# A change to a kernel

A Trainium2 kernel in Tile. Each change is traced through the code before it is run; then its result is given, and at the end why.

## The inputs

From the reference program:

~~~python
D_MODEL = 1024
BATCH = 1
SEQ = 256
DEPTH = 2
CHUNK = 64
N_META = 16
N_EVEN = (DEPTH + 1) // 2
N_ODD = DEPTH // 2
EPS = 1e-6
D_FF = 4 * D_MODEL
HG_HEADS = 4
HG_K = 128
HG_V = (D_MODEL // 2) // HG_HEADS
HG_KW = HG_HEADS * HG_K
HG_VW = HG_HEADS * HG_V
MLA_HEADS = 4
NOPE = 128
ROPE = 64
V_DIM = (D_MODEL // 2) // MLA_HEADS
QK_DIM = NOPE + ROPE
Q_RANK = 256
KV_RANK = 256
ROPE_THETA = 10000.0
Q_BLOCK = 128
IN_SPLITS = (HG_KW, 2 * HG_KW, 2 * HG_KW + HG_VW, 2 * HG_KW + 2 * HG_VW,
             2 * HG_KW + 2 * HG_VW + Q_RANK, 2 * HG_KW + 2 * HG_VW + Q_RANK + KV_RANK)
IN_COLS = 2 * HG_KW + 2 * HG_VW + Q_RANK + KV_RANK + ROPE
POOL_WINDOWS = (2, 4, 8, 16)
POOL_GROUPS = len(POOL_WINDOWS)
POOL_G = D_MODEL // POOL_GROUPS
N_A_LAYERS = DEPTH // 2
N_B_LAYERS = DEPTH - N_A_LAYERS
CONV_WIDTH = 3
N_HEADS = 8
HEAD_DIM = D_MODEL // (2 * N_HEADS)
V_HEAD_DIM = 2 * HEAD_DIM
QK_WIDTH = N_HEADS * 2 * HEAD_DIM
V_WIDTH = N_HEADS * V_HEAD_DIM
PLE_DIM = 256
def setup_inputs(seed=0):
    out = dict(first_inputs(seed))
    for name, value in second_inputs(seed + 1).items():
        if name != "x":
            out[name + "_2"] = value
    return out
def setup_inputs(seed=0):
    import zlib
    import numpy as np
    out = dict(_drawn_inputs(seed))
    spreads = {}
    factors = {'mlp_norm': 8.31,
     'hgrn_out_norm': 33.159,
     'mla_q_a_norm': 8.0,
     'mla_kv_a_norm': 8.0,
     'q_norm': 8.0,
     'k_norm': 8.0,
     'g_pre_ple_2': 41.216,
     'g_subln_2': 171.904,
     'pool_scale': 18.729,
     'g_pre_mix_2': 6.242,
     'g_post_mix_2': 36.174,
     'g_pre_ffn_2': 17.832,
     'g_post_ffn_2': 38.2,
     'g_post_ple_2': 38.679,
     'g_kv_2': 8.0,
     'rel_bias_2': 7.839,
     'diff_lambda_2': 4.13}
    for name, (base, spread) in spreads.items():
        noise = np.random.default_rng([zlib.crc32(name.encode()), seed]).standard_normal(out[name].shape)
        drawn = base * np.exp(spread * noise) if base else spread * noise
        out[name] = __import__('jax').numpy.asarray(drawn.astype(out[name].dtype))
    for name, factor in factors.items():
        out[name] = (out[name] * factor).astype(out[name].dtype)
    return out
~~~

## The kernel

This version passes the check below. Parts that the changes do not touch are left out, as marked.

~~~python
from contextlib import ExitStack
import math
import numpy as np
import concourse.bass as bass
import concourse.tile as tile
from concourse import mybir
from concourse._compat import with_exitstack
F32 = mybir.dt.float32
F32R = mybir.dt.float32r
I32 = mybir.dt.int32
AF = mybir.ActivationFunctionType
ALU = mybir.AluOpType
AX = mybir.AxisListType
PSUM = mybir.MemoryType.PSUM if hasattr(mybir, "MemoryType") else bass.MemoryType.PSUM
P = 128
D = 1024
KB = D // P
NM = 16
L = 272
FF = 4096
FF2 = 2816
NF2 = FF2 // P
EPS = 1e-6
NEG = -1.0e30
LAMBDA_INIT = 0.8 - 0.6 * math.exp(-0.3 * 1)
HP = 600
FFN_ORDER = [4, 0, 5, 1, 6, 2, 7, 3] + list(range(8, NF2))
SC_ORDER = (3, 0, 4, 1, 2, 5, 6, 7)
SC_FIRST = ((0, 1), (0, 2), (0, 0), (1, 1), (1, 2), (1, 0), (2, 1), (2, 2))
LEVELS = (32, 16, 8, 4, 2, 1)
def _blk(w, k, m):
    return w[k * P:(k + 1) * P, m * P:(m + 1) * P]
def _swap(w):
    half = w.shape[-1] // 2
    return np.concatenate([w[..., half:], w[..., :half]], axis=-1)
def _in_tile(w, t):
    if t == "kr":
        kr = w[:, 2560:2624]
        cols = np.concatenate([_swap(kr), kr], axis=1)
    else:
        c0 = {"q": 0, "f": 512, "v": 1024, "g": 1536, "cq": 2048, "ckv": 2304}[t[:-1]] + P * int(t[-1])
        cols = w[:, c0:c0 + P]
    return np.concatenate([_blk(cols, k, 0) for k in range(KB)], axis=1)
def _up(w, m):
    return np.concatenate([_blk(w, k, m) for k in range(KB)], axis=1)
def _q_up(w, pair):
    out = []
    for h in (2 * pair, 2 * pair + 1):
        c = w[:, 192 * h:192 * h + 192]
        rope = c[:, P:192]
        r2 = np.concatenate([_swap(rope), rope], axis=1)
        out += [_blk(c, 0, 0), _blk(c, 1, 0), _blk(r2, 0, 0), _blk(r2, 1, 0)]
    return np.concatenate(out, axis=1)
def _kv_k(w):
    return np.concatenate([_blk(w, k, 2 * h) for h in range(4) for k in range(2)], axis=1)
def _kv_v(w):
    v = np.concatenate([w[:, 256 * h + P:256 * h + 256] for h in range(4)], axis=1)
    return np.concatenate([v[:P], v[P:]], axis=1)
def _rows(w, k):
    return w[k * P:(k + 1) * P]
ORDER = ("L16 cq ckv kr Q0 L32 L8 K0 K1 RK Q1 KR L2 L1 v2 kd RQ v0 vv v3 v1 L4 S0 eb vt S2 st H1 S1 g2 g1 H0 g0 g3").split()
ON_POOL = (5, 7, 9, 11, 12, 13, 16, 23, 25, 28, 29, 30, 31, 32)
SEG_IN = {"cq": ["cq0", "cq1"], "ckv": ["ckv0", "ckv1"], "kr": ["kr"], **{f"{a}{j}": [f"{a}{j}"] for j in range(4) for a in "vg"}}
def weight_plan():
    plan = []
    def add(key, fn):
        plan.append((key, fn))
    def ins(ts):
        for t in ts:
            add(("in", t), lambda a, t=t: _in_tile(a["w_in"][0], t))
# ... lines 71 to 93 left out
    def proj(i):
        for k in range(2):
            add(("proj", i, k), lambda a, i=i, k=k: _rows(a["w_ple_proj_2"][i], k))
# ... lines 97 to 102 left out
    def ffn(i):
        for k in range(KB):
            add(("ffu", i, k), lambda a, k=k: np.concatenate(
                [_rows(a["w_ffn_up_2"][i], k)[:, 0:512], _rows(a["w_ffn_up_2"][i], k)[:, FF2:FF2 + 512]], axis=1))
        for f in range(4, NF2):
            add(("gate", i, f), lambda a, f=f: _up(a["w_ffn_up_2"][i], f))
            add(("upp", i, f), lambda a, f=f: _up(a["w_ffn_up_2"][i], NF2 + f))
        for k in range(NF2):
            add(("ffd", i, k), lambda a, k=k: _rows(a["w_ffn_down_2"][i], k))
        for k in range(KB):
            add(("pleg", i, k), lambda a, k=k: _rows(a["w_ple_gate_2"][i], k))
# ... lines 114 to 130 left out
    ffn(1)
    return plan
def _fm(v):
    v = np.asarray(v)
    return v.reshape(-1, P).T
COLS = {}
def pack_cols(a):
    out, off = [], 0
    def add(name, m):
        nonlocal off
        m = np.asarray(m)
        COLS[name] = (off, m.shape[1])
        out.append(m)
        off += m.shape[1]
    def rope(g):
        r = g[P:]
        return np.concatenate([_swap(r), r])[:, None]
    for i in range(2):
        add(f"mix_norm{i}", _fm(a["mix_norm"][i]))
# ... lines 150 to 153 left out
    add("kva", _fm(a["mla_kv_a_norm"][0]))
    add("qn", np.asarray(a["q_norm"][0])[:P, None])
    add("qr", rope(np.asarray(a["q_norm"][0])))
    add("kn", np.asarray(a["k_norm"][0])[:P, None])
    add("kr", rope(np.asarray(a["k_norm"][0])))
    add("pscale", _fm(a["pool_scale"][0]))
# ... lines 160 to 162 left out
            add(f"fc{i}_{t}", _fm(a["w_ffn_conv_2"][i, t]))
    return np.ascontiguousarray(np.concatenate(out, axis=1))
ROWS = ["g_pre_mix_2", "g_post_mix_2", "g_pre_ffn_2", "g_post_ffn_2", "g_pre_ple_2", "g_post_ple_2"]
def pack_rows(a):
    rows = [np.asarray(a[n])[i] for n in ROWS for i in range(2)] + [np.asarray(a["g_kv_2"])]
    return np.ascontiguousarray(np.stack(rows))
def row_of(name, i=0):
    return 12 if name == "g_kv_2" else 2 * ROWS.index(name) + i
def const_tables():
    s = np.arange(P)[:, None]
    t = np.arange(P)[None, :]
    parts, where, off = [], {}, 0
    def add(name, m):
        nonlocal off
        where[name] = (off, m.shape[1])
        parts.append(m.astype(np.float32))
        off += m.shape[1]
    add("eye", s == t)
    add("rope_rows", (s >= 64) & (t >= 0))
    add("fold", s % 64 == t)
    add("mask0", s == t)
    for m in LEVELS:
        add(f"mask{m}", (s // 64 == t // 64) & (s // (2 * m) == t // (2 * m)) & (s % (2 * m) < m) & (t % (2 * m) >= m))
    half = 32
    inv = 10000.0 ** (-np.arange(half, dtype=np.float32) / np.float32(half))
    ang = np.arange(L, dtype=np.float32)[None, :] * inv.astype(np.float32)[:, None]
    cos, sin = np.cos(ang), np.sin(ang)
    add("cs", np.concatenate([-sin, sin, cos, cos], axis=0))
    add("anti", s + t == P - 1)
    return np.ascontiguousarray(np.concatenate(parts, axis=1)), where
def bucket_table():
    dist = np.arange(256)
    ratio = np.maximum(dist, 1).astype(np.float32) / np.float32(16)
    large = 16 + (np.log(ratio).astype(np.float32) / np.float32(math.log(128 / 16)) * np.float32(16)).astype(np.int32)
    large = np.minimum(large, 31)
    bucket = np.where(dist < 16, dist, large)
    hot = np.zeros((33, 384), np.float32)
    for e in range(383):
        d = 255 - e
        hot[bucket[d] if d >= 0 else 32, e] = 1.0
    hot[32, 383] = 1.0
    return hot
CONSTS, CWHERE = const_tables()
NCONST = CONSTS.shape[1] - P
@with_exitstack
def tile_forward(ctx: ExitStack, tc: tile.TileContext, wts, hT_in, pT_in, cols_in, rows_in, gsub_in, lam_in,
                 relb_in, consts_in, hot_in, out, dbg=None, stop=None):
    nc = tc.nc
    V, S, G, T = nc.vector, nc.scalar, nc.gpsimd, nc.tensor
    plan = [k for k, _ in weight_plan()]
    const = ctx.enter_context(tc.tile_pool(name="const", bufs=1, reuse_waits="tile"))
    dram = ctx.enter_context(tc.tile_pool(name="dram", bufs=1, space=bass.MemoryType.DRAM))
    banks = {}
    def psum_pool(stack, name, nmm, nsm, nacc):
        banks["pool"] = stack.enter_context(
            tc.tile_pool(name=name, bufs=1, space=bass.MemoryType.PSUM, reuse_waits="tile"))
        banks["n"] = {"mm": nmm, "sm": nsm, "acc": nacc}
    def ps(name="mm", tag="mm"):
        return banks["pool"].tile([P, 512], F32, tag=tag, name=name, bufs=banks["n"][tag])
    def sm(name="sm"):
        return ps(name, "sm")
    cols = const.tile([P, cols_in.shape[1]], F32, name="cols")
    eye = const.tile([P, P], F32, name="eye")
    eps = const.tile([P, 1], F32, name="eps")
    V.memset(eps, EPS)
    mhalf = const.tile([P, 12], F32, name="mhalf")
    V.memset(mhalf, -0.5)
    def col(name, j=0, n=1):
        o = COLS[name][0] + j
        return cols[:, o:o + n]
    rawp = ctx.enter_context(tc.tile_pool(name="rawp", bufs=4))
    splitA = ctx.enter_context(tc.tile_pool(name="splitA", bufs=5))
    FIRST = 2
    class Stream:
        def __init__(self):
            self.parts, self.raw = {}, {}
            self.done = self.used = self.loaded = 0
            self.wide = None
            self.cap = len(plan)
            self.cuts = {0: (slice(0, 512), slice(512, 1024))}
            self.between = lambda c: None
            self.limit = max(i for i, k in enumerate(plan) if k[0] == "out") + 1 + FIRST
            self.ahead = 4
        def widen(self, pool):
            self.wide, self.first, self.limit, self.ahead = pool, self.limit, len(plan), 6
        def load(self, upto):
            while self.loaded < min(upto, self.limit):
                n = self.loaded
                src = self.raw[n] = rawp.tile([P, 1024], F32, tag="raw", name="raw")
                for c in self.cuts.get(n, (slice(0, 1024),)):
                    nc.sync.dma_start(src[:, c], wts[n][:, c])
                    self.between(c.stop)
                self.loaded += 1
        def emit(self, upto):
            while self.done < min(upto, self.limit, self.cap):
                n = self.done
                self.load(n + 1)
                src = self.raw.pop(n)
                pool = splitA if self.wide is None or (n - self.first) % 8 >= 3 else self.wide
                hi = pool.tile([P, 1024], F32R, tag="hi", name="hi")
                lo = pool.tile([P, 1024], F32R, tag="lo", name="lo")
                for c in self.cuts.get(n, (slice(0, 1024),)):
                    S.activation(hi[:, c], src[:, c], AF.Copy)
                    (G if n in ON_POOL else V).tensor_tensor(lo[:, c], src[:, c], hi[:, c].bitcast(F32), ALU.subtract)
                self.parts[n] = (hi, lo)
                self.done += 1
            if self.cap < len(plan):
                self.load(min(upto, self.done + 4))
        def get(self, *key):
            n = self.used
            assert plan[n] == key, (plan[n], key)
            self.used += 1
            self.emit(n + 1 + self.ahead)
            return self.parts.pop(n)
    ws = Stream()
    def mm3(o, wh, wl, xh, xl, start, stop):
        T.matmul(o, wh, xh, start=start, stop=False)
        T.matmul(o, wh, xl, start=False, stop=False)
        T.matmul(o, wl, xh, start=False, stop=stop)
    def mm3a(o, xh, xl, wh, wl, start, stop):
        T.matmul(o, xh, wh, start=start, stop=False)
        T.matmul(o, xh, wl, start=False, stop=False)
        return T.matmul(o, xl, wh, start=False, stop=stop)
    def split(hi, lo, src, eng=V):
        ins = S.activation(hi, src, AF.Copy)
        return ins, eng.tensor_tensor(lo, src, hi.bitcast(F32), ALU.subtract)
    TG = ((0, NM), (NM, NM + P), (NM + P, L))
    blk1 = ExitStack()
    main1 = blk1.enter_context(tc.tile_pool(name="main1", bufs=1, reuse_waits="tile"))
    h = main1.tile([P, KB, L], F32, name="h")
    uh = main1.tile([P, KB, L], F32R, name="uh")
    ul = main1.tile([P, KB, L], F32R, name="ul")
    R2 = main1.tile([P, L], F32, name="R2")
    mixs = ExitStack()
    ps1 = ExitStack()
    psum_pool(ps1, "ps1", 2, 6, 0)
    nc.sync.dma_start(cols, cols_in)
    nc.sync.dma_start(h[:, 0:2, :], hT_in[:, 0:2, :])
    ws.between = lambda c: c == 512 and nc.sync.dma_start(h[:, 2:4, :], hT_in[:, 2:4, :])
    ws.emit(1)
    ws.between = lambda c: None
    nc.sync.dma_start(h[:, 4:8, :], hT_in[:, 4:8, :])
    ws.emit(4)
    S.preload_act_table_set("natural_log_exp_and_others")
    ctabp = mixs.enter_context(tc.tile_pool(name="ctab", bufs=1, reuse_waits="tile"))
    ctab = ctabp.tile([P, NCONST], F32, name="ctab")
    nc.sync.dma_start(ctab, consts_in[:, 0:NCONST])
    V.tensor_copy(eye, ctab[:, CWHERE["eye"][0]:CWHERE["eye"][0] + P])
    def ct(name):
        o, n = CWHERE[name]
        return ctab[:, o:o + n]
    ones = const.tile([P, P], F32, name="ones")
    V.memset(ones, 1.0)
    zero = const.tile([P, 1], F32, name="zero")
    V.memset(zero, 0.0)
    def rstd_exp(o, src, n):
        S.activation(o, src, AF.Ln, bias=eps, scale=1.0 / n)
        S.activation(o, o, AF.Exp, scale=-0.5)
    mx = mixs.enter_context(tc.tile_pool(name="mx", bufs=1, reuse_waits="tile"))
    def T4(name, dt=F32):
        return mx.tile([P, 4 * L], dt, tag="T4", name=name, bufs=13)
    def row1(name, tag="row", bufs=4):
        return mx.tile([P, L], F32, tag=tag, name=name, bufs=bufs)
    def row(name):
        return rowp.tile([P, L], F32, tag="row", name=name, bufs=4)
    rowp = mx
    def v4(t):
        return t.rearrange("p (h t) -> p h t", h=4)
    def hs(t, j, n=1):
        return t[:, j * L:(j + n) * L]
    def hg_split(m, gname, t0=0):
        S.activation(uh[:, m, t0:], h[:, m, t0:], AF.Copy, scale=col(gname, m))
        V.scalar_tensor_tensor(ul[:, m, t0:], h[:, m, t0:], col(gname, m), uh[:, m, t0:].bitcast(F32), ALU.mult, ALU.subtract)
    smask = T4("smask")
    G.memset(smask, 1.0)
    G.memset(v4(smask)[:, :, 0:1], 0.0)
    G.memset(v4(smask)[:, :, NM:L].rearrange("p h (n g) -> p h n g", g=64)[:, :, :, 0:1], 0.0)
    pss = sm("pss")
    for k in range(KB):
        hg_split(k, "mix_norm0")
    def in_gemm(t):
        wh, wl = ws.get("in", t)
        o = ps("z" + t, "sm" if t[0] == "f" else "mm")
        for k in range(KB):
            mm3(o[:, :L], wh[:, k * P:(k + 1) * P], wl[:, k * P:(k + 1) * P], uh[:, k, :], ul[:, k, :], k == 0, k == KB - 1)
        return o[:, :L]
    zf = [in_gemm(f"f{j}") for j in range(3)]
    sqs = [T4("sq0"), T4("sq0")]
    for i in range(2):
        S.activation(sqs[i], h[:, 4 * i:4 * i + 4, :].rearrange("p k t -> p (k t)"), AF.Square)
    V.tensor_tensor(sqs[0], sqs[0], sqs[1], ALU.add)
    V.tensor_tensor(hs(sqs[0], 0, 2), hs(sqs[0], 0, 2), hs(sqs[0], 2, 2), ALU.add)
    for k in range(2):
        T.matmul(pss[:, :L], ones, hs(sqs[0], k), start=k == 0, stop=k == 1)
    r0 = mx.tile([P, L], F32, name="r0")
    rstd_exp(r0, pss[:, :L], D)
    def in_tile(t, dst):
        V.tensor_tensor(dst, in_gemm(t), r0, ALU.mult)
    lbw = mx.tile([P, 4], F32, name="lbw")
    lbs = mx.tile([P, 4], F32, name="lbs")
    lb = mx.tile([P, 4], F32, name="lb")
    l1m = mx.tile([P, 4], F32, name="l1m")
    V.tensor_tensor(lbw, col("lb", 0, 4), col("lb", 0, 4), ALU.subtract)
    S.activation(lbw, lbw, AF.Exp)
    V.reciprocal(lbs, lbw)
    V.tensor_tensor(lbw, lbw, lbs, ALU.mult)
    V.tensor_tensor(lb, lbw, lbw, ALU.subtract)
    S.activation(l1m, lb, AF.Ln, bias=1.0, scale=-1.0)
    kT, Ab, Eg = T4("kT"), T4("Ab"), T4("Eg")
    b = T4("b")
    for pair in range(2):
        F, A, E, B_ = (hs(t, 2 * pair, 2) for t in (kT, Ab, Eg, b))
        for j in range(2):
            V.tensor_tensor(hs(kT, 2 * pair + j), zf[2 * pair + j] if 2 * pair + j < 3 else in_gemm("f3"), r0, ALU.mult)
        S.activation(A, F, AF.Abs)
        S.activation(A, A, AF.Exp, scale=-1.0)
        S.activation(A, A, AF.Ln, bias=1.0)
        V.scalar_tensor_tensor(A, F, 0.0, A, ALU.min, ALU.subtract)
        V.tensor_scalar(E, F, -1.0, 80.0, ALU.mult, ALU.min)
        S.activation(E, E, AF.Exp)
        for j in range(2 * pair, 2 * pair + 2):
# ... lines 384 to 394 left out
    att = [mx.tile([n, 4, n], F32, name=f"att{i}") for i, n in enumerate((NM, P, P))]
# ... lines 396 to 400 left out
            def right(t):
                return t if m == 0 else t.rearrange("p (b g) -> p b g", g=2 * m)[:, :, m:2 * m]
# ... lines 403 to 414 left out
    def level(m):
        X = T4("X")
        QK = T4("QK")
        if m >= 16:
            def parts(t):
                w = v4(t)[:, :, NM:L].rearrange("p h (n g) -> p h n g", g=2 * m)
                return w[:, :, :, 0:m], w[:, :, :, m:2 * m], w[:, :, :, m - 1:m]
        else:
            def parts(t):
                w = t.rearrange("p (n g) -> p n g", g=2 * m)
                return w[:, :, 0:m], w[:, :, m:2 * m], w[:, :, m - 1:m]
# ... lines 426 to 457 left out
    krs = mx.tile([P, L], F32, name="krs")
    krr = mx.tile([P, L], F32, name="krr")
    def rotary_key():
        in_tile("kr", krz)
        S.activation(krs, krz, AF.Square)
        V.scalar_tensor_tensor(krm, krz, col("kr"), ct("cs"), ALU.mult, ALU.mult)
        pf = sm("pf")
        T.matmul(pf[:, :L], ct("fold"), krm, start=True, stop=True)
        S.activation(krr, pf[:, :L], AF.Copy)
# ... lines 467 to 469 left out
    QN, QR, KN, KR, RK, RQ = [], [], [], [], [], []
    rqk = mx.tile([P, 24], F32, name="rqk")
    def heads_rstd(sq, scale, bias, c0):
        pq = sm("prq")
        for hd in range(4):
            for gi, (a0, a1) in enumerate(TG):
                c = 3 * hd + gi
                T.matmul(pq[:, c:c + 1], sq[:, hd * L + a0:hd * L + a0 + P], ones[:, 0:1], start=True, stop=True)
        r = rqk[:, c0:c0 + 12]
        V.tensor_scalar(r, pq[:, 0:12], scale, bias, ALU.mult, ALU.add)
        G.tensor_tensor(r, r, mhalf, ALU.pow)
        return [r[:, 3 * hd:3 * hd + 3] for hd in range(4)]
# ... lines 482 to 498 left out
    def query_heads(i):
# ... lines 500 to 504 left out
        for hd in (2 * i, 2 * i + 1):
# ... lines 506 to 521 left out
            t = mx.tile([P, L], F32, name=f"QR{hd}")
            S.activation(t, pf[:, :L], AF.Copy)
            QR.append(t)
    def scaled_keys():
        for hd in range(4):
            pr = sm("prk")
            for gi, (a0, a1) in enumerate(TG):
                n = a1 - a0
                T.matmul(pr[:, a0:a1], RK[hd][:, gi:gi + 1].to_broadcast([P, P]), eye[:, 0:n], start=True, stop=True)
            V.tensor_tensor(KN[hd], pr[:, :L], KN[hd], ALU.mult)
            t = mx.tile([P, L], F32, name=f"KR{hd}")
            V.tensor_tensor(t, pr[:, :L], krr, ALU.mult)
            KR.append(t)
    vatt = []
    def values():
        ch, cl = lat["ckv"]
        wvh, wvl = ws.get("kvv", 0)
        for gi, (a0, a1) in enumerate(TG):
            o = sm("pvv")
            for k in range(2):
                mm3a(o, ch[:, k, a0:a0 + P], cl[:, k, a0:a0 + P], wvh[:, k * 512:(k + 1) * 512], wvl[:, k * 512:(k + 1) * 512],
                     k == 0, k == 1)
            t = mx.tile([P, 512], F32, name=f"vatt{gi}")
            S.activation(t, o, AF.Copy)
            vatt.append(t)
    ptm = mx.tile([P, 512], F32, name="ptm")
    G.memset(ptm, 0.0)
    def softmax_group(gi):
# ... lines 550 to 554 left out
        mxv = mx.tile([n, 4], F32, tag="mxv", name="mxv", bufs=2)
        smv = mx.tile([n, 4], F32, tag="smv", name="smv", bufs=2)
# ... lines 557 to 568 left out
        for hd in heads:
            V.tensor_scalar(prv[:, hd, :], prv[:, hd, :], smv[:, hd:hd + 1], None, ALU.mult)
            pt = sm("ptr")
            for ki in range(gi + 1):
# ... lines 573 to 589 left out
    def to_tokens(src, name):
        res = []
        for gi, (a0, a1) in enumerate(TG):
            n = a1 - a0
            pt = sm("pt")
            for j in range(4):
                T.transpose(pt[0:n, j * P:(j + 1) * P], src[:, j * L + a0:j * L + a1], eye)
            d = mx.tile([n, 512], F32, name=f"{name}{gi}")
            S.activation(d, pt[0:n, :], AF.Copy)
            res.append(d)
        return res
    tok = {}
    eb, kd, qe = T4("eb"), T4("kd"), T4("qe")
    elast = mx.tile([P, 4, 4], F32, name="elast")
    def decay():
        S.activation(eb, b, AF.Exp)
        G.tensor_tensor(qe, q, eb, ALU.mult)
        V.tensor_copy(elast.unsqueeze(3), v4(eb)[:, :, NM:L].rearrange("p h (n g) -> p h n g", g=64)[:, :, :, 63:64])
    def decayed_keys():
        bm, br = v4(b)[:, :, 0:NM], v4(b)[:, :, NM:L].rearrange("p h (n g) -> p h n g", g=64)
        V.tensor_tensor(v4(kd)[:, :, 0:NM], bm[:, :, NM - 1:NM].to_broadcast([P, 4, NM]), bm, ALU.subtract)
        V.tensor_tensor(v4(kd)[:, :, NM:L].rearrange("p h (n g) -> p h n g", g=64),
                        br[:, :, :, 63:64].to_broadcast([P, 4, 4, 64]), br, ALU.subtract)
        S.activation(kd, kd, AF.Exp)
        G.tensor_tensor(kd, kd, kT, ALU.mult)
        tok["k"] = to_tokens(kd, "ktok")
    states = [None]
    def state(gi, p0, cn):
        pst = sm("pst")
# ... lines 619 to 622 left out
        ns = mx.tile([P, 512], F32, tag="st", name="st", bufs=3)
        if st is None:
            S.activation(ns, pst, AF.Copy)
        else:
            for hd in range(4):
                V.scalar_tensor_tensor(ns[:, hd * P:(hd + 1) * P], st[:, hd * P:(hd + 1) * P],
                                       elast[:, hd, len(states) - 2:len(states) - 1], pst[:, hd * P:(hd + 1) * P],
                                       ALU.mult, ALU.add)
        states.append(ns)
    def all_states():
        for c in ((0, 0, NM), (1, 0, 64), (1, 64, 64), (2, 0, 64)):
            state(*c)
    on = T4("on")
    def linear_group(gi):
# ... lines 637 to 655 left out
        yield
    ea = [None, (T4("eah", F32R), T4("eal", F32R))]
    soft = {}
    def run(gen):
        for _ in gen:
            pass
    def scores_2():
        soft[2] = softmax_group(2)
        next(soft[2])
    seg = {"cq": lambda: latent("cq", "qa"), "ckv": lambda: latent("ckv", "kva"), "kr": rotary_key,
           "KR": scaled_keys, "RK": lambda: RK.extend(heads_rstd(lat["sqk"], 1.0 / 192, EPS, 12)), "RQ": lambda: RQ.extend(heads_rstd(lat["sqq"], 1.0, 192.0 * EPS, 0)),
           "vv": values, "vt": lambda: tok.update(v=to_tokens(vT, "vtok")), "eb": decay, "kd": decayed_keys, "st": all_states, "S2": scores_2}
    for i in range(2):
# ... lines 669 to 682 left out
    next(lin)
    done = next(soft[2])
    with tc.issue_after(done.ins):
        silu = S.activation(sg, sg, AF.Silu)
    with tc.issue_after(silu.ins):
# ... lines 688 to 693 left out
    class SumSq:
        def __init__(self, t0, tag="mm"):
            self.o = ps("pssq", tag)
            self.t0, self.n = t0, 0
        def add(self, m):
            if self.n == 0:
                sq = self.sum = rowp.tile([P, L], F32, tag="sqsum", name="sqsum", bufs=1)
            else:
                sq = row("sqh")
            S.activation(sq[:, self.t0:], h[:, m, self.t0:], AF.Square)
            self.n += 1
            if 1 < self.n < KB:
                G.tensor_tensor(self.sum[:, self.t0:], self.sum[:, self.t0:], sq[:, self.t0:], ALU.add)
            self.sq = sq
        def total(self):
            for i, t in enumerate((self.sum, self.sq)):
                T.matmul(self.o[:, self.t0:L], ones, t[:, self.t0:], start=i == 0, stop=i == 1)
            return self.o[:, :L]
# ... lines 712 to 746 left out
    splitB = ctx.enter_context(tc.tile_pool(name="splitB", bufs=3, side="right", reuse_waits="tile"))
    ws.widen(splitB)
    xp = ctx.enter_context(tc.tile_pool(name="xp", bufs=1, side="right", reuse_waits="tile"))
    x = [xp.tile([P, D], F32, name=f"x{t}") for t in range(2)]
    def gain(name, i=0):
        g = xp.tile([P, D], F32, tag="gain", name="gain", bufs=2)
        nc.sync.dma_start(g, rows_in[row_of(name, i)].partition_broadcast(P))
        return g
    tmp1 = blk1.enter_context(tc.tile_pool(name="tmp1", bufs=1, reuse_waits="tile"))
    rowp = tmp1
    def open_hidden(name):
        st = ExitStack()
        pool = st.enter_context(tc.tile_pool(name=name, bufs=1, reuse_waits="tile"))
        return st, [[pool.tile([P, 8, L], F32R, name=f"a{c}{i}") for i in range(4)] for c in "hl"]
    hid, (ah, al) = open_hidden("hid0")
    def relu_sq(o, m, t0):
        t = tmp1.tile([P, L], F32, tag="rl", name="rl", bufs=3)
        S.activation(t[:, t0:], o[:, t0:L], AF.Relu)
        S.activation(t[:, t0:], t[:, t0:], AF.Square)
        split(ah[m // 8][:, m % 8, t0:], al[m // 8][:, m % 8, t0:], t[:, t0:])
    def up_gemm(i, m, t0):
        wh, wl = ws.get(f"up{i}", m)
        o = ps("pup")
        for k in range(KB):
            mm3(o[:, t0:L], wh[:, k * P:(k + 1) * P], wl[:, k * P:(k + 1) * P], uh[:, k, t0:], ul[:, k, t0:], k == 0, k == KB - 1)
        relu_sq(o, m, t0)
    def split_p(raw, parts):
        split(parts[:, 0:512], parts[:, 512:1024], raw)
        return [parts[:, 512 * j:512 * j + 512].rearrange("p (k t) -> p k t", k=2) for j in range(2)]
    biasD = dram.tile([KB, 384], F32, name="biasD")
    def bias_rows():
        relb = xp.tile([33, KB], F32, name="relb")
        V.memset(relb[32:33, :], NEG)
        nc.gpsimd.dma_start(relb[0:32, :], relb_in)
        hot = tmp1.tile([33, 384], F32, tag="hot", name="hot", bufs=1)
        nc.gpsimd.dma_start(hot, hot_in)
        pe = ps("pbias")
        T.matmul(pe[0:KB, 0:384], relb, hot, start=True, stop=True)
        evec = tmp1.tile([KB, 384], F32, tag="hot", name="evec", bufs=1)
        S.activation(evec, pe[0:KB, 0:384], AF.Copy)
        nc.gpsimd.dma_start(biasD, evec)
    nlam = xp.tile([P, 1], F32, name="nlam")
    def minus_lambda():
        lv = xp.tile([1, 256], F32, name="lv")
        nc.gpsimd.dma_start(lv, lam_in)
        lp = xp.tile([1, 2, 64], F32, name="lp")
        lvv = lv.rearrange("p (a b c) -> p a b c", a=2, b=2)
        V.tensor_tensor(lp, lvv[:, :, 0, :], lvv[:, :, 1, :], ALU.mult)
        ls = xp.tile([1, 2], F32, name="ls")
        V.tensor_reduce(ls, lp, AX.X, ALU.add)
        S.activation(ls, ls, AF.Exp)
        l1 = xp.tile([1, 2], F32, name="l1")
# ... lines 799 to 813 left out
    praw = xp.tile([P, D], F32, tag="gain", name="pin", bufs=2)
    for i in range(2):
        nc.gpsimd.dma_start(praw[:, i * 512:(i + 1) * 512], pT_in[i].rearrange("p k t -> p (k t)"))
    p0 = split_p(praw[:, 0:512], xp.tile([P, D], F32R, tag="gain", name="pin", bufs=2))
    ss = None
    for m in range(KB):
        o = ps("pdn")
# ... lines 821 to 825 left out
        t = tmp1.tile([P, L], F32, tag="rl", name="dn", bufs=3)
        V.tensor_tensor(t, o[:, :L], R2, ALU.mult)
        V.tensor_tensor(h[:, m, :], h[:, m, :], t, ALU.add)
        if ss is None:
            ss = SumSq(0)
        ss.add(m)
# ... lines 832 to 838 left out
    biasT = dram.tile([P, KB, 256], F32, name="biasT")
    pool_st = ExitStack()
    tmp2 = pool_st.enter_context(tc.tile_pool(name="tmp2", bufs=1, reuse_waits="tile"))
    def bias_tables():
        anti = tmp2.tile([P, P], F32, name="anti")
        nc.gpsimd.dma_start(anti, consts_in[:, NCONST:NCONST + P])
        for i in range(4):
            hank = tmp2.tile([P, 2, 256], F32, tag="hank", name="hank", bufs=4)
            nc.scalar.dma_start(hank, bass.AP(biasD.tensor, biasD.offset + 768 * i, [[1, P], [384, 2], [1, 256]]))
            pf = ps("pflip", "acc")
            T.matmul(pf, anti, hank, start=True, stop=True)
            bsb = tmp2.tile([P, 512], F32, tag="bsb", name="bsb", bufs=2)
            S.activation(bsb, pf, AF.Copy)
            nc.scalar.dma_start(biasT[:, 2 * i:2 * i + 2, :], bsb.rearrange("p (h c) -> p h c", h=2))
    wp = [ws.get("pool", 0), ws.get("pool", 1)]
    zs, wins = {}, {}
    def windows(g, eng):
        win, w = zs[g], 1
        while w < 2 << g:
            nw = tmp2.tile([P, 2, L], F32, tag=f"wp{g // 2}", name="wp", bufs=4)
            lo_ = 2 * w - 1
            eng.tensor_tensor(nw[:, :, lo_:], win[:, :, lo_:], win[:, :, lo_ - w:L - w], ALU.add)
            win, w = nw, 2 * w
        wins[g] = win, w
    r1 = None
    for g in (2, 3, 0, 1):
        wh, wl = wp[g // 2]
        z = zs[g] = tmp2.tile([P, 2, L], F32, name=f"zp{g}")
# ... lines 867 to 873 left out
        if r1 is None:
            r1 = tmp2.tile([P, L], F32, name="rp")
# ... lines 876 to 881 left out
    prj = [[dram.tile([P, D], F32, name=f"prj{i}{t}") for t in range(2)] for i in range(2)]
    def proj(i, ph, pl, pe):
        w = [ws.get("proj", i, k) for k in range(2)]
        for t in range(2):
            for n in range(2):
                o = ps("pprj", "acc")
                for k in range(2):
                    mm3a(o, ph[:, k, t * P:(t + 1) * P], pl[:, k, t * P:(t + 1) * P], w[k][0][:, n * 512:(n + 1) * 512],
                         w[k][1][:, n * 512:(n + 1) * 512], k == 0, k == 1)
                S.activation(pe[2 * t + n], o, AF.Copy)
                nc.scalar.dma_start(prj[i][t][:, n * 512:(n + 1) * 512], pe[2 * t + n])
    pes = [tmp2.tile([P, 512], F32, name=f"pe{n}") for n in range(8)]
    proj(0, *p0, pes[0:4])
    p1 = split_p(praw[:, 512:1024], tmp2.tile([P, D], F32R, name="p1"))
# ... lines 896 to 924 left out
    r2t = [tmp1.tile([P, 1], F32, name=f"r2t{t}") for t in range(2)]
    po = ps("pst1")
    for m in range(KB):
        sq = row("sqh")
        S.activation(sq[:, NM:], h[:, m, NM:], AF.Square)
        if m == 0:
            ssum = tmp1.tile([P, L], F32, name="ssum")
# ... lines 932 to 938 left out
    marks = []
    def act_gemm(key, nk, xh, xl, tail, mid=lambda: None, last=False, bound=True, at={}):
        acc = [[ps(f"acc{t}", "acc") for _ in range(2)] for t in range(2)]
        held = {}
        if bound:
            ws.cap = ws.used + nk + 8 - tail
        def one(t, k, ns=(0, 1)):
            wh, wl = held[k]
            for n in ns:
                ins = mm3a(acc[t][n], xh(k, t), xl(k, t), wh[:, n * 512:(n + 1) * 512],
                           wl[:, n * 512:(n + 1) * 512], k == 0, k == nk - 1)
            return ins
# ... lines 951 to 955 left out
        for k in range(nk - tail, nk):
            held[k] = ws.get(*key, k)
            if k in at:
                at[k]()
            one(0, k)
        mid()
# ... lines 962 to 969 left out
            for k in range(4):
                T.transpose(pt[:, k * P:(k + 1) * P], h[:, 4 * i + k, NM + t * P:NM + (t + 1) * P], eye)
            S.activation(x[t][:, i * 512:(i + 1) * 512], pt, AF.Copy)
    acc = act_gemm(("dn1",), FF // P, lambda k, t: ah[k // 8][:, k % 8, NM + t * P:NM + (t + 1) * P],
                   lambda k, t: al[k // 8][:, k % 8, NM + t * P:NM + (t + 1) * P], 6)
    H2 = (slice(0, 512), slice(512, 1024))
    def halves(src):
        return src if isinstance(src, list) else [src[:, n] for n in H2]
    x01 = [xp.tile([P, 1], F32, name=f"x01{t}") for t in range(2)]
    for t in range(2):
        V.tensor_copy(x01[t], r2t[t])
    def fin_mlp(t, then):
        for i, n in enumerate(H2):
            V.scalar_tensor_tensor(x[t][:, n], acc[t][i], x01[t], x[t][:, n], ALU.mult, ALU.add)
            then(i)
    fin_mlp.lead = 1
    hid.close()
    blk1.close()
    def dump():
        for t in range(2):
            nc.sync.dma_start(dbg[t * P:(t + 1) * P, :], x[t])
    if stop == "h1":
        for t in range(2):
            fin_mlp(t, lambda i: None)
        return dump()
    t2 = ctx.enter_context(tc.tile_pool(name="t2", bufs=1, reuse_waits="tile"))
    up_ = ctx.enter_context(tc.tile_pool(name="u2", bufs=1, reuse_waits="tile"))
    def big(name):
        return t2.tile([P, D], F32, tag="xn", name=name, bufs=4)
    def row_rstd(src, between=lambda ins: None):
        s = t2.tile([P, 4], F32, tag="ss", name="ss", bufs=4)
        junk = t2.tile([P, 512], mybir.dt.bfloat16, tag="junk", name="junk", bufs=1)
        for i, v in enumerate(halves(src)):
            square = S.activation(junk, v, AF.Square, accum_out=s[:, i:i + 1])
            if i == 0:
                between(square)
        V.tensor_scalar(s[:, 2:3], s[:, 0:1], 1.0 / D, EPS, ALU.mult, ALU.add)
        V.scalar_tensor_tensor(s[:, 3:4], s[:, 1:2], 1.0 / D, s[:, 2:3], ALU.mult, ALU.add)
        r = t2.tile([P, 1], F32, tag="rs", name="rs", bufs=8)
        G.tensor_tensor(r, s[:, 3:4], mhalf[:, 0:1], ALU.pow)
        return r, square
    def new_u(name):
        return (up_.tile([P, KB, 256], F32R, tag="uh", name=name + "h", bufs=1),
                up_.tile([P, KB, 256], F32R, tag="ul", name=name + "l", bufs=1))
    def features_of(u, t, i, xn):
        pt = ps("ptf")
        for k in range(4):
            T.transpose(pt[:, k * P:(k + 1) * P], xn[:, (4 * i + k) * P:(4 * i + k + 1) * P], eye)
        pv = pt.rearrange("p (k t) -> p k t", k=4)
        with tc.high_priority(offset=HP):
            return split(u[0][:, 4 * i:4 * i + 4, t * P:(t + 1) * P], u[1][:, 4 * i:4 * i + 4, t * P:(t + 1) * P], pv)
    def normed(t, g, r=None):
        xn = big("xn")
        for n in H2:
            if r is None:
                V.tensor_tensor(xn[:, n], x[t][:, n], g[:, n], ALU.mult)
            else:
                V.scalar_tensor_tensor(xn[:, n], x[t][:, n], r, g[:, n], ALU.mult, ALU.mult)
        return xn
    def lay_out(u, xns):
        for t in range(2):
            for i in range(2):
                features_of(u, t, i, xns[t])
    def post_norm(src, t, g, then):
        y = big("y")
        v = halves(src)
        V.tensor_tensor(y[:, H2[1]], v[1], g[:, H2[1]], ALU.mult)
        r, square = row_rstd(src, lambda ins: V.tensor_tensor(y[:, H2[0]], v[0], g[:, H2[0]], ALU.mult))
        for i, n in enumerate(H2):
            V.scalar_tensor_tensor(x[t][:, n], y[:, n], r, x[t][:, n], ALU.mult, ALU.add)
            then(i)
        return square
    def post_fin(acc, g):
        def fin(t, then):
            return post_norm(acc[t], t, g, then)
        fin.lead = 3
        return fin
    def boundary(fin, u, g):
        rr, xns = [], {}
        def scaled(t):
            def then(i):
                if i == 0:
                    xns[t] = big("xn")
                V.tensor_tensor(xns[t][:, H2[i]], x[t][:, H2[i]], g[:, H2[i]], ALU.mult)
            return then
        for t in range(2):
            with ExitStack() as order:
                if t == 1:
                    for ins in laid:
                        order.enter_context(tc.issue_after(ins.ins))
                with tc.high_priority(offset=HP):
                    square = fin(t, scaled(t))
            def prepare(n, ins):
                with ExitStack() as order:
                    if ins is not None:
                        order.enter_context(tc.issue_after(ins.ins))
                    ws.emit(ws.used + n)
            if t == 0:
                ws.cap = len(plan)
                prepare(fin.lead + 8 - len(marks), square)
                with tc.high_priority(offset=HP), tc.issue_after(marks[fin.lead].ins):
                    laid = [features_of(u, 0, i, xns[0]) for i in range(2)][1]
                prepare(5, laid[0])
            else:
                prepare(8, square)
            rr.append(row_rstd(x[t])[0])
        return rr, {k: lambda k=k: features_of(u, 1, k - 4, xns[1]) for k in (4, 5)}
    def half(a, t):
        return a[:, :, t * P:(t + 1) * P]
    def ws_tile(key, u, o):
        wh, wl = ws.get(*key)
        for k in range(KB):
            mm3(o, wh[:, k * P:(k + 1) * P], wl[:, k * P:(k + 1) * P], u[0][:, k, :], u[1][:, k, :], k == 0, k == KB - 1)
        return o
    def first_tiles(key, ux, rr, at, u, g):
        xns = []
        at[6] = lambda: xns.extend(normed(t, g, rr[t]) for t in range(2))
        def mid():
            lay_out(u, xns)
        acc = act_gemm(key, KB, lambda k, t: half(ux[0], t)[:, k], lambda k, t: half(ux[1], t)[:, k], KB, mid, bound=False, at=at)
        tok = []
        for t in range(2):
            y = big("ft")
            for i, n in enumerate(H2):
                S.activation(y[:, n], acc[t][i], AF.Copy, scale=rr[t])
            tok.append(y)
        def block(n):
            o = ps("pfb", "acc")[:, 0:256]
            for t in range(2):
                T.transpose(o[:, t * P:(t + 1) * P], tok[t][:, n * P:(n + 1) * P], eye)
            return o
        return block
    def conv(dst, src, names, j):
        S.activation(dst, src, AF.Copy, scale=col(names + "2", j))
        V.scalar_tensor_tensor(dst[:, 1:], src[:, 0:255], col(names + "1", j), dst[:, 1:], ALU.mult, ALU.add)
        V.scalar_tensor_tensor(dst[:, 2:], src[:, 0:254], col(names + "0", j), dst[:, 2:], ALU.mult, ALU.add)
    def short_conv(fin):
        g = gain("g_pre_mix_2", 0)
        hs = ExitStack()
        hp = hs.enter_context(tc.tile_pool(name="hidc", bufs=1, reuse_waits="tile"))
        sh = hp.tile([P, KB, 256], F32R, name="sh")
        sl = hp.tile([P, KB, 256], F32R, name="sl")
        rr, at = boundary(fin, (sh, sl), g)
        gp = gain("g_post_mix_2", 0)
        def tail(j, pc, pu, pb):
            gc = t2.tile([P, 256], F32, tag="f1", name="gc", bufs=3)
            S.activation(gc, pc, AF.Copy)
            V.tensor_tensor(gc, pu, gc, ALU.mult)
            y = t2.tile([P, 256], F32, tag="f2", name="y", bufs=3)
            conv(y, gc, "sc", j)
            V.tensor_tensor(y, pb, y, ALU.mult)
            split(sh[:, j, :], sl[:, j, :], y)
        u = new_u("sc")
        block = first_tiles(("sc8",), (sh, sl), rr, at, u, g)
        for j in SC_ORDER:
            outs = []
            for part in (1, 2, 0):
                if (j, part) in SC_FIRST:
                    outs.append(block(SC_FIRST.index((j, part))))
                else:
                    outs.append(ws_tile(("sci", j, part), u, ps("psc")[:, 0:256]))
            tail(j, *outs)
        acc = act_gemm(("sco",), KB, lambda k, t: half(sh, t)[:, k], lambda k, t: half(sl, t)[:, k], KB)
        hs.close()
        return post_fin(acc, gp)
    def conv_ffn(i, fin):
        g = gain("g_pre_ffn_2", i)
        hs = ExitStack()
        hp = hs.enter_context(tc.tile_pool(name="hidf", bufs=1, reuse_waits="tile"))
        fa = [hp.tile([P, NF2 - KB, 256], F32R, name="fa" + c) for c in "hl"]
        ux = [hp.tile([P, KB, 256], F32R, name="fb" + c) for c in "hl"]
        def fpart(c, f):
            return fa[c][:, f, :] if f < NF2 - KB else ux[c][:, f - (NF2 - KB), :]
        rr, at = boundary(fin, ux, g)
        gp = gain("g_post_ffn_2", i)
        def gate_tail(f, pg):
            a = t2.tile([P, 256], F32, tag="f1", name="a", bufs=3)
            conv(a, pg, f"fc{i}_", f)
            S.activation(a, a, AF.Silu)
            return a
        def up_tail(f, pu, a):
            c = t2.tile([P, 256], F32, tag="f2", name="c", bufs=3)
            conv(c, pu, f"fc{i}_", NF2 + f)
            G.tensor_tensor(c, c, a, ALU.mult)
            split(fpart(0, f), fpart(1, f), c, G)
        u = new_u("ff")
        block = first_tiles(("ffu", i), ux, rr, at, u, g)
        for f in FFN_ORDER:
            a = gate_tail(f, block(f) if f < 4 else ws_tile(("gate", i, f), u, ps("pg")[:, 0:256]))
            up_tail(f, block(4 + f) if f < 4 else ws_tile(("upp", i, f), u, ps("pu")[:, 0:256]), a)
        acc = act_gemm(("ffd", i), NF2, lambda k, t: fpart(0, k)[:, t * P:(t + 1) * P],
                       lambda k, t: fpart(1, k)[:, t * P:(t + 1) * P], 6)
        hs.close()
        return post_fin(acc, gp)
    def ple(i, fin):
        g = gain("g_pre_ple_2", i)
        hs = ExitStack()
        hp = hs.enter_context(tc.tile_pool(name="pjp", bufs=1, reuse_waits="tile"))
        u = [hp.tile([P, KB, 256], F32R, name="pl" + c) for c in "hl"]
        rr, at = boundary(fin, u, g)
        gp = gain("g_post_ple_2", i)
        pj = []
        for t in range(2):
            w = hp.tile([P, D], F32, name=f"pj{t}")
            nc.sync.dma_start(w, prj[i][t])
            pj.append(w)
        acc = act_gemm(("pleg", i), KB, lambda k, t: half(u[0], t)[:, k], lambda k, t: half(u[1], t)[:, k], KB, last=i == 1, at=at)
        def done(t, then):
            s = big("sgm")
            for i, n in enumerate(H2):
                S.activation(s[:, n], acc[t][i], AF.Sigmoid, scale=rr[t])
                V.tensor_tensor(s[:, n], s[:, n], pj[t][:, n], ALU.mult)
            square = post_norm(s, t, gp, then)
            if t == 1:
                hs.close()
            return square
        done.lead = 4
        return done
    def diff_attention(fin):
        gkv = gain("g_kv_2")
        gq = gain("g_pre_mix_2", 1)
        u = new_u("kv")
        rr, at = boundary(fin, u, gkv)
        att_s = ExitStack()
        ap_ = att_s.enter_context(tc.tile_pool(name="attp", bufs=1, reuse_waits="tile"))
        uo = (ap_.tile([P, KB, 256], F32R, name="uoh"), ap_.tile([P, KB, 256], F32R, name="uol"))
        uq = (ap_.tile([P, KB, 256], F32R, name="uqh"), ap_.tile([P, KB, 256], F32R, name="uql"))
        Rb = ap_.tile([P, 256], F32, name="Rb")
        xqs = []
        at[6] = lambda: xqs.extend(normed(t, gq) for t in range(2))
        def queries():
            lay_out(uq, xqs)
            pr = ps("prr")
            for t in range(2):
                T.matmul(pr[:, t * P:(t + 1) * P], rr[t].to_broadcast([P, P]), eye, start=True, stop=True)
            S.activation(Rb, pr[:, 0:256], AF.Copy)
        rq = [ap_.tile([P, 1], F32, name=f"rq{t}") for t in range(2)]
        for t in range(2):
            V.tensor_scalar(rq[t], rr[t], 0.125, None, ALU.mult)
        gs = ap_.tile([P, P], F32, name="gs")
        nc.gpsimd.dma_start(gs, gsub_in[0].partition_broadcast(P))
        V.tensor_scalar(gs, gs, 1.0 - LAMBDA_INIT, None, ALU.mult)
        acc = act_gemm(("wv",), KB, lambda k, t: half(u[0], t)[:, k], lambda k, t: half(u[1], t)[:, k], KB, queries, bound=False, at=at)
        vk = [ap_.tile([P, D], F32, name=f"vk{t}") for t in range(2)]
        for t in range(2):
            for i, n in enumerate(H2):
                S.activation(vk[t][:, n], acc[t][i], AF.Copy, scale=rr[t])
        gp = gain("g_post_mix_2", 1)
        kts, qts, ats, pos, ons = {}, {}, {}, {}, {}
        def kq(key, hd, uu, store, tag):
            o = ws_tile((key, hd), uu, ps("pkq")[:, 0:256])
            d = ap_.tile([P, 256], F32, tag=tag, name=tag, bufs=3)
            if key == "wk":
                V.tensor_tensor(d, o, Rb, ALU.mult)
            else:
                S.activation(d, o, AF.Copy)
            store[hd] = d
        def softmax(hd):
            kt, qt = kts.pop(hd), qts.pop(hd)
            biasb = ap_.tile([P, 256], F32, tag="biasb", name="biasb", bufs=2)
            nc.sync.dma_start(biasb, biasT[:, hd, :])
            for t in range(2):
                n = (t + 1) * P
                sc = [ps("scr", "acc")[:, 0:n] for _ in range(2)]
                for m in range(2):
                    T.matmul(sc[m], qt[64 * m:64 * m + 64, t * P:(t + 1) * P], kt[64 * m:64 * m + 64, 0:n],
                             start=True, stop=True)
                lg = ap_.tile([P, 2 * n], F32, tag=f"lg{t}", name="lg", bufs=4 - t)
                lgv = lg[:, 0:2 * n].rearrange("p (m c) -> p m c", m=2)
                for m in range(2):
                    V.scalar_tensor_tensor(lgv[:, m, :], sc[m], rq[t], biasb[:, 256 - n:256], ALU.mult, ALU.add)
                mv = ap_.tile([P, 2], F32, tag="mv", name="mv", bufs=4)
                V.tensor_reduce(mv, lgv, AX.X, ALU.max, negate=True)
                sm = ap_.tile([P, 2], F32, tag="sm", name="sm", bufs=4)
                for m in range(2):
                    S.activation(lgv[:, m, :], lgv[:, m, :], AF.Exp, bias=mv[:, m:m + 1], accum_out=sm[:, m:m + 1])
                V.reciprocal(sm, sm)
                V.tensor_tensor(sm[:, 1:2], sm[:, 1:2], nlam, ALU.mult)
                S.activation(lgv[:, 1, :], lgv[:, 1, :], AF.Copy, scale=sm[:, 1:2])
                V.scalar_tensor_tensor(lgv[:, 0, :], lgv[:, 0, :], sm[:, 0:1], lgv[:, 1, :], ALU.mult, ALU.add)
                ats[hd, t] = lgv
        def pv(hd):
            if hd % 2 == 0:
                pos[hd // 2] = ps("pov")
            po = pos[hd // 2].rearrange("p (e t d) -> p e t d", e=2, t=2)
            pt = ps("pta")
            for i, (t, kk) in enumerate(((0, 0), (1, 0), (1, 1))):
                T.transpose(pt[:, i * P:(i + 1) * P], ats[hd, t][:, 0, kk * P:(kk + 1) * P], eye)
            ptb = ap_.tile([P, 384], F32, tag="ptb", name="ptb2", bufs=2)
            S.activation(ptb, pt[:, 0:384], AF.Copy)
            for i, (t, kk) in enumerate(((0, 0), (1, 0), (1, 1))):
                T.matmul(po[:, hd % 2, t, :], ptb[:, i * P:(i + 1) * P], vk[kk][:, hd * P:(hd + 1) * P],
                         start=(kk == 0), stop=(kk == t))
        def subln(pair):
            po = pos.pop(pair).rearrange("p (a d) -> p a d", a=4)
            sq = ap_.tile([P, 4, P], F32, tag="sq4", name="sq4", bufs=1)
            S.activation(sq, po, AF.Square)
            s4 = ap_.tile([P, 4], F32, tag="s4", name="s4", bufs=2)
            V.tensor_reduce(s4, sq, AX.X, ALU.add)
            V.tensor_scalar(s4, s4, 1.0 / P, EPS, ALU.mult, ALU.add)
            G.tensor_tensor(s4, s4, mhalf[:, 0:4], ALU.pow)
            on = ap_.tile([P, 4, P], F32, tag="on", name="on", bufs=1)
            for a_ in range(4):
                V.scalar_tensor_tensor(on[:, a_, :], po[:, a_, :], s4[:, a_:a_ + 1], gs, ALU.mult, ALU.mult)
            ons[pair] = on
        def features(pair):
            on = ons.pop(pair)
            pt = ps("ptn")
            for a_ in range(4):
                T.transpose(pt[:, a_ * P:(a_ + 1) * P], on[:, a_, :], eye)
            split(uo[0][:, 2 * pair:2 * pair + 2, :].rearrange("p k t -> p (k t)"),
                  uo[1][:, 2 * pair:2 * pair + 2, :].rearrange("p k t -> p (k t)"), pt)
        for i in range(KB + 3):
            if i < KB:
                kq("wk", i, u, kts, "kt")
                kq("wq", i, uq, qts, "qt")
            if 1 <= i <= KB:
                softmax(i - 1)
            if i >= 3:
                pv(i - 3)
                if i % 2 == 0:
                    subln((i - 3) // 2)
                elif 5 <= i < KB:
                    features((i - 5) // 2)
        acc = act_gemm(("wo",), KB, lambda k, t: half(uo[0], t)[:, k], lambda k, t: half(uo[1], t)[:, k], KB,
                       at={4: lambda: features(2), 6: lambda: features(3)})
        att_s.close()
        return post_fin(acc, gp)
    fin = fin_mlp
    for name, fn in (("x0mix", short_conv), ("x0ffn", lambda f: conv_ffn(0, f)), ("x0", lambda f: ple(0, f)),
                     ("x1mix", diff_attention), ("x1ffn", lambda f: conv_ffn(1, f)), ("x1", lambda f: ple(1, f))):
        fin = fn(fin)
        if stop == name and name != "x1":
            for t in range(2):
                fin(t, lambda i: None)
            return dump()
    for t in range(2):
        fin(t, lambda i, t=t: nc.sync.dma_start(out[t * P:(t + 1) * P, H2[i]], x[t][:, H2[i]]))
def pack_inputs(a):
    a = {k: np.asarray(v) for k, v in a.items()}
# ... lines 1310 to 1326 left out
def kernel(**inputs):
    import concourse.bacc as _bacc
    import concourse.tile as _tile
    from concourse.bass_utils import run_bass_kernel_spmd as _run
    arrays = pack_inputs(inputs)
    nc = _bacc.Bacc("TRN2", target_bir_lowering=False, num_devices=1)
    aps = {n: nc.dram_tensor(n, v.shape, mybir.dt.from_np(v.dtype), kind="ExternalInput").ap() for n, v in arrays.items()}
    out = nc.dram_tensor("out_0_dram", (256, D), F32, kind="ExternalOutput").ap()
    with _tile.TileContext(nc) as tc:
        tile_forward(tc, out=out, **aps)
    r = _run(nc, [arrays], core_ids=[0])
    return r.results[0]["out_0_dram"].reshape(1, 256, D)
~~~

## The check

Each version is built for the chip and then run in the instruction-level simulator with its race detector on. The run must end, and the outputs must be finite and agree with the reference within bounds. A version can fail by a data race, a semaphore race, a deadlock, NaN or inf, wrong values, a read of memory that it has not written, or a refusal by the build. The simulator fills memory that was never written with NaN and refuses most reads of bytes that still belong to an earlier tile. Tile gives a tile its slot at its first write; tiles of one tag take their slots in the order in which the code first writes them, while other ready work may be reordered; a deadlock over slots is found when the kernel is built. The race detector takes semaphore waits and drains, with what follows from them, as order. Queue order serves between TensorE's matmuls and transposes, except in the row-tile case below; on another engine it does not order a compute instruction's write after an earlier compute instruction's read, whatever the distance. It also counts as data races, when nothing orders them, two engines on one PSUM bank and 32-partition quadrant, reads included; two matmuls from different row tiles of one tiling mode into one bank and quadrant; and two Pool instructions in which different Q7 cores both read or both write the same 16 partitions, the cores being counted from each operand's start partition. A wait on an engine's compute instruction covers its earlier compute instructions. Most reads of SBUF or PSUM bytes last written under another tensor's name are refused, padding included.

## Change 1, to the kernel above

~~~diff
--- before.py
+++ after.py
@@ -1073,7 +1073,7 @@
             else:
                 prepare(8, square)
             rr.append(row_rstd(x[t])[0])
-        return rr, {k: lambda k=k: features_of(u, 1, k - 4, xns[1]) for k in (4, 5)}
+        return rr, {fin.lead + 1 + i: lambda i=i: features_of(u, 1, i, xns[1]) for i in range(2)}
     def half(a, t):
         return a[:, :, t * P:(t + 1) * P]
     def ws_tile(key, u, o):
~~~

### Trace

1. The single hunk alters the dictionary returned by `boundary`. Its keys were 4 and 5; they become `fin.lead + 1 + i` for i = 0, 1. The values still call `features_of(u, 1, i, xns[1])`, which touches a "mm" PSUM bank (name "ptf") and writes `u[0]` and `u[1]` at `[:, 4*i:4*i+4, 128:256]`. No tag, shape or semaphore is named differently.

2. Values of `fin.lead`: `fin_mlp.lead = 1`, `post_fin` sets `fin.lead = 3`, and `ple` sets `done.lead = 4`. The keys become:
   - `short_conv` (fin_mlp): 2, 3
   - `conv_ffn(0)`, `ple(0)`, `conv_ffn(1)` and `ple(1)` (each after a post_fin): 4, 5
   - `diff_attention` (after `ple(0)`): 5, 6

   The expression is evaluated when the dictionary is built, and `i=i` binds each index, so late binding does no harm.

3. First boundary, `short_conv`. The consumer is `for k in range(nk - tail, nk)` with nk = tail = 8, so k runs 0..7, and `if k in at: at[k]()` precedes `one(0, k)`. Trip 0 finds no key; trips 2 and 3 lay out feature blocks 0..3 and 4..7 of token tile 1; trip 6 runs the `normed` lambda set in `first_tiles`; trip 7 has no key. Could moving the layout from trips 4, 5 to 2, 3 read something early? `xns[1]` is filled by `fin(1, scaled(1))`, traced inside `boundary` before the dictionary is returned, and Tile tracks that dependency. Of `ux`, `one(0, k)` reads `half(ux[0], 0)` and `half(ux[1], 0)` only, columns 0..127, laid out earlier through `laid`. The writes of columns 128..255 are traced before `mid()`. Part of `act_gemm` is left out, including what follows `mid()`, so the exact t = 1 loop is not visible. The key move here only makes the write earlier.

4. Does the earlier trip close a slot cycle in `short_conv`? The transposes wait for `fin(1)`, which reads the previous `acc[1]`; those matmuls are already traced. The new accumulators' t = 0 banks need the previous `acc[0]`, read by `fin(0)`. Neither wait points back at the new layout. At trip 2 fewer weight splits have been traced ahead than at trip 4, so this placement adds no visible demand on the weight slots. No cycle appears in the printed lines.

5. The boundaries with lead 3 have keys 4 and 5, the old numbers. `first_tiles` adds `at[6]`, which collides with neither. `ple` adds none. These four places are unchanged.

6. `diff_attention` receives `done` from `ple(0)`: lead 4, keys 5 and 6. After `rr, at = boundary(fin, u, gkv)` comes `at[6] = lambda: xqs.extend(normed(t, gq) for t in range(2))`. Does this add an entry or replace one? Key 6 now already holds the i = 1 layout, so plain dictionary assignment replaces it. Trips of the "wv" gemm: k = 4 has no entry, k = 5 lays out blocks 0..3, k = 6 runs only `normed`. `features_of(u, 1, 1, xns[1])` is never called.

7. Who else could write `u[*][:, 4:8, 128:256]`? `boundary` itself lays out t = 0 only. `queries()` calls `lay_out(uq, xqs)`, a different pair of tiles. So those elements of the "kv" tiles have no writer. Their readers are printed: the "wv" gemm takes `half(u[0], t)[:, k]` for both t, and `kq("wk", i, u, ...)` runs `ws_tile`, whose `mm3` reads `u[0][:, k, :]` over all 256 columns for k = 0..7, blocks 4..7 included.

8. What do those bytes hold? `new_u("kv")` uses tags "uh" and "ul" with bufs=1, whose previous occupant is `new_u("ff")` of `conv_ffn(0)`, the same shape [P, 8, 256]. `features_of` had filled that tile through `lay_out`. The kv tile takes the slot at its first write, so the unwritten quarter still carries the ff tile's data. The read is therefore of another tile's bytes, refused before any finite but wrong key or value could reach the output.

9. Weighing: the moved trips in `short_conv` look sound, and lead 3 is unchanged. The key collision in `diff_attention` does not depend on the schedule: blocks 4..7 of token tile 1 are read without being written in that tile. Wrong values would follow only if the stale read were allowed. The forecast is a refused read of stale bytes at the value projection or the first key tile.

Verdict before the run: it reads memory that it has not written, or goes out of bounds (chance of passing: 2 in 100).

### Result

The version read memory that it had not written, or went out of bounds.

~~~text
RuntimeError: Attempt to read data for sbuf tensor kvh_9640 (id: 1233) accessed memory that's potentially conflicting with
  - ffh_7430 (line 1012, id: 957)
~~~

## Trying a fix

Step 6 found the overwritten key 6; steps 7 and 8 give the message's pair: `kvh_9640` is read where `ffh_7430` still owns the bytes. `normed` needs a free trip before `queries()`. Trip 7 provides one, keeps both layouts on lead-based trips and preserves their order before `normed`.

~~~diff
--- before.py
+++ after.py
@@ -1197,5 +1197,5 @@
         Rb = ap_.tile([P, 256], F32, name="Rb")
         xqs = []
-        at[6] = lambda: xqs.extend(normed(t, gq) for t in range(2))
+        at[7] = lambda: xqs.extend(normed(t, gq) for t in range(2))
         def queries():
             lay_out(uq, xqs)
~~~

Keys 5, 6 and 7 now coexist, so every block of the "kv" tiles is written before its readers, and `xqs` is filled before `mid()` runs `queries()`. The order of the "xn" tiles stays as in the passing kernel, and no space is added. The remaining risk is a slot cycle from the moved layouts, in `short_conv` on trips 2 and 3 or here, which the refused read may have hidden; none shows in the printed lines. Chance of passing: 90 in 100.

The patched version passed the check.

The pass confirms that nothing else in this check stops the layouts on the lead-based trips, in `short_conv` or in `diff_attention`; the patched version was not run on a chip. The refused read could not have hidden a slot cycle in `short_conv`: a deadlock over slots is found when the kernel is built, and the refusal came from the simulator, after the build. Only a cycle made by the restored layout or the moved `normed` in `diff_attention` was still open. The patch cures the fault, because the dropped layout is traced again. It adds no ordering for the check's sake and keeps the whole change; only `normed` moves, one trip later. `first_tiles` also sets `at[6]`, but its callers' keys stop at 5, so no printed place needs mending.

## Why change 1 failed

The case is decided by two rules: assigning to a key already in a Python dictionary replaces its entry, and the check refuses most reads of bytes that still belong to an earlier tile, these matmul reads included. Before the change the fixed keys 4 and 5 kept both layouts clear of the caller's own entry. A chip would be harmed as well (not run): by the code, values and keys would be computed from the earlier FFN features.

The trace in hindsight. Steps 6 to 8 decided it, and the run bore them out.

Step 4 holds in "At trip 2 fewer weight splits have been traced ahead than at trip 4". With `bound=False` the `act_gemm` sets no new cap, and each `get` emits only to n + 1 + `self.ahead`, with `ahead` 6, or n + 7. At trip 2 the target is 9 past the starting index, beyond the 8 that `prepare(8, square)` had reached; at trip 4 it is 11. Step 4's "No cycle appears in the printed lines" agrees with the pass of the patched version, which keeps trips 2 and 3 in `short_conv`. Step 3 left the t = 1 loop open, as its lines are left out.

To carry over. When the keys of a returned dictionary become computed, evaluate them at every caller and compare them with the keys each caller assigns afterwards, since an equal key silently drops a layout that is the only writer of part of a tile.
